# A change to a kernel

A Trainium2 kernel in raw Bass for eight cores. Each change is traced through the code before it is run; then its result is given, and at the end why.

## The inputs

From the reference program:

~~~python
D_MODEL = 1024
BATCH = 1
SEQ = 2048
DEPTH = 1
DN_HEADS = 4
DN_HEAD_DIM = 128
DN_WIDTH = DN_HEADS * DN_HEAD_DIM
CONV_WIDTH = 4
CHUNK = 64
DA_HEADS = 4
DA_QK_DIM = 64
DA_V_DIM = 2 * DA_QK_DIM
DA_WIDTH = DA_HEADS * DA_V_DIM
DA_QK_WIDTH = DA_HEADS * 2 * DA_QK_DIM
LAYER_INDEX = 0
LAMBDA_INIT = 0.8 - 0.6 * math.exp(-0.3 * LAYER_INDEX)
Q_BLOCK = 128
EPS = 1e-6
NEG_INF = -1e30
IN_SPLITS = (3 * DN_WIDTH, DN_WIDTH, DN_HEADS, DN_HEADS,
             DA_QK_WIDTH, DA_QK_WIDTH, DA_WIDTH, DA_WIDTH,
             D_MODEL, D_MODEL)
N_IN = sum(IN_SPLITS)
IN_SPLIT_IDX = [int(i) for i in np.cumsum(IN_SPLITS)[:-1]]
kernel_name = "hybrid_gdn_diffattn_gated_merge"
_drawn_inputs = setup_inputs
def setup_inputs(seed: int = 0) -> dict:
    key = jax.random.key(seed)
    ks = jax.random.split(key, 20)
    nrm = lambda k, shape, s: jax.random.normal(k, shape, jnp.float32) * s
    dt = jnp.exp(jax.random.uniform(ks[5], (DN_HEADS,), jnp.float32,
                                    math.log(1e-3), math.log(1e-1)))
    return {
        "x": nrm(ks[0], (BATCH, SEQ, D_MODEL), 1.0),
        "norm_w": 1.0 + nrm(ks[1], (D_MODEL,), 0.02),
        "w_in": nrm(ks[2], (D_MODEL, N_IN), D_MODEL ** -0.5),
        "conv_w": nrm(ks[3], (CONV_WIDTH, 3 * DN_WIDTH), CONV_WIDTH ** -0.5),
        "a_log": jnp.log(jax.random.uniform(ks[4], (DN_HEADS,), jnp.float32, 1.0, 16.0)),
        "dt_bias": dt + jnp.log(-jnp.expm1(-dt)),
        "dn_norm_w": 1.0 + nrm(ks[6], (DN_HEAD_DIM,), 0.02),
        "q_norm_w": 1.0 + nrm(ks[7], (DA_QK_DIM,), 0.02),
        "k_norm_w": 1.0 + nrm(ks[8], (DA_QK_DIM,), 0.02),
        "lambda_q1": nrm(ks[9], (DA_QK_DIM,), 0.1),
        "lambda_k1": nrm(ks[10], (DA_QK_DIM,), 0.1),
        "lambda_q2": nrm(ks[11], (DA_QK_DIM,), 0.1),
        "lambda_k2": nrm(ks[12], (DA_QK_DIM,), 0.1),
        "da_norm_w": 1.0 + nrm(ks[13], (DA_V_DIM,), 0.02),
        "w_out_a": nrm(ks[14], (DN_WIDTH, D_MODEL), DN_WIDTH ** -0.5),
        "w_out_b": nrm(ks[15], (DA_WIDTH, D_MODEL), DA_WIDTH ** -0.5),
        "w_out": nrm(ks[16], (D_MODEL, D_MODEL), D_MODEL ** -0.5),
    }
def setup_inputs(seed=0):
    import zlib
    import numpy as np
    out = dict(_drawn_inputs(seed))
    spreads = {}
    factors = {'norm_w': 3.575,
     'dn_norm_w': 27.694,
     'q_norm_w': 8.0,
     'k_norm_w': 8.0,
     'lambda_q1': 28.768,
     'lambda_k1': 43.231,
     'lambda_k2': 34.456,
     'da_norm_w': 35.109,
     'lambda_q2': 8.0}
    for name, (base, spread) in spreads.items():
        noise = np.random.default_rng([zlib.crc32(name.encode()), seed]).standard_normal(out[name].shape)
        drawn = base * np.exp(spread * noise) if base else spread * noise
        out[name] = __import__('jax').numpy.asarray(drawn.astype(out[name].dtype))
    for name, factor in factors.items():
        out[name] = (out[name] * factor).astype(out[name].dtype)
    return out
~~~

## The kernel

This version passes the check below. Parts that the changes do not touch are left out, as marked.

~~~python
from contextlib import ExitStack
import numpy as np
import concourse.bass as bass
from concourse import mybir
F32 = mybir.dt.float32
F32R = mybir.dt.float32r
BF16 = mybir.dt.bfloat16
ALU = mybir.AluOpType
ACT = mybir.ActivationFunctionType
AX_X = mybir.AxisListType.X
P = 128
CORES = 8
# ... lines 13 to 20 left out
TT = SEQ // P
OT = OWN // P
NB = 512
TG = SEQ // NB
# ... lines 25 to 43 left out
class Constants:
    MADE = ("ident", "tri_incl", "ident_b")
    def __init__(self, nc, k, ins, ctx):
        self.nc, self.k, self.ins = nc, k, ins
        sem = lambda n: ctx.enter_context(nc.semaphore("const_" + n))
# ... lines 49 to 58 left out
    def pool(self, pool):
# ... lines 60 to 64 left out
        nc.gpsimd.affine_select(out=k.ident[:, :], in_=k.ident[:, :], compare_op=ALU.not_equal, fill=1.0,
                                base=0, pattern=[[-1, P]], channel_multiplier=1).then_inc(s_made, 1)
        nc.gpsimd.affine_select(out=k.tri_incl[:, :], in_=k.tri_incl[:, :], compare_op=ALU.is_ge, fill=0.0,
                                base=0, pattern=[[1, P]], channel_multiplier=-1).then_inc(s_made, 1)
# ... lines 69 to 74 left out
class Stored:
    def __init__(self, nc, ctx):
        sem = lambda n: ctx.enter_context(nc.semaphore("stored_" + n))
        self.norm, self.v, self.convs = ([sem(f"{n}{i}") for i in range(2)] for n in ("keys_queries", "values", "convs"))
        self.rows = [sem(f"rows{i}") for i in range(4)]
# ... lines 80 to 83 left out
class Decay:
    V = ("bias", "neg", "abs", "max0", "one_plus", "g_pos", "g", "b_plus", "beta")
    A = ("exp_a", "exp_abs", "exp_b", "ln", "eg", "erest", "elast")
    def __init__(self, nc, k, ins, ctx, ps):
        self.nc, self.k, self.ins, self.ps = nc, k, ins, ps
        sem = lambda n: ctx.enter_context(nc.semaphore("dc_" + n))
        sb = lambda n, s: ctx.enter_context(nc.sbuf_tensor("dc_" + n, s, F32))
# ... lines 91 to 93 left out
        self.s_ld, self.s_v, self.s_a, self.s_mm, self.s_m = (sem(n) for n in ("loaded", "vector_done", "scalar_done", "summed", "masks"))
# ... lines 95 to 97 left out
    def pool_masks(self, pool):
# ... lines 99 to 102 left out
        nc.gpsimd.affine_select(out=gt[:, :], in_=gt[:, :], compare_op=ALU.is_gt, fill=0.0, base=0,
                                pattern=[[-1, P]], channel_multiplier=1).then_inc(self.s_m, 1)
# ... lines 105 to 150 left out
def pool_pair_mask(nc, k, pool, s_m, room):
# ... lines 152 to 154 left out
    nc.gpsimd.affine_select(out=not_up, in_=not_up, compare_op=ALU.is_gt, fill=NEG, base=0,
                            pattern=[[1, P]], channel_multiplier=-1).then_inc(s_m, 1)
# ... lines 157 to 159 left out
def phase_attn_proj(nc, k, ins, h_hi, h_lo, w_in, q_s, k_s, v_s):
# ... lines 161 to 163 left out
    PIECE = 2
# ... lines 165 to 175 left out
    with ExitStack() as ctx:
        const = Constants(nc, k, ins, ctx)
        sem = lambda n: ctx.enter_context(nc.semaphore("ap_" + n))
        sb = lambda n, s, d=F32: ctx.enter_context(nc.sbuf_tensor("ap_" + n, s, d))
# ... lines 180 to 216 left out
        def _(sp):
            def load_w(cat):
                for j in range(PIECES):
                    rows = slice(j * PIECE, (j + 1) * PIECE)
# ... lines 221 to 264 left out
        def _(pool):
# ... lines 266 to 278 left out
        def _(act):
# ... lines 280 to 344 left out
        def _(dve):
# ... lines 346 to 415 left out
        def _(pe):
            def transpose(n):
                m = order[n]
                pe.wait_ge(s_kn, m + 1)
                if m >= 2:
                    pe.wait_ge(s_lo, m - 1)
                for h in range(HEADS):
                    last = nc.tensor.transpose(psT[:, m % 2, h * P:(h + 1) * P], kn[:, m % 2, h * P:(h + 1) * P], k.ident[:, :])
                last.then_inc(s_tr, 1)
# ... lines 425 to 435 left out
            for n, (cat, t) in enumerate(tiles):
                rows = slice(t * P, (t + 1) * P)
# ... lines 438 to 449 left out
                for c in range(KT):
                    if n == first_of[cat] and c % PIECE == 0:
                        pe.wait_ge(s_wlo, cat * PIECES + c // PIECE + 1)
                    stat = (h_hi[:, c, rows], h_lo[:, c, rows])
# ... lines 454 to 468 left out
def phase_chan_proj(nc, k, h_hi, h_lo, w_in, a_s, qa_s, z_s, g_s):
# ... lines 470 to 501 left out
        for there, group in ((turn.new_weights, tiles), (turn.conv, convs), (turn.conv and (turn.own or turn.tile < HEADS), normed),
                             (not turn.conv, gate_rows), (not turn.own, kv_units), (turn.own, own_units)):
# ... lines 504 to 507 left out
    with ExitStack() as ctx:
        sem = lambda n: ctx.enter_context(nc.semaphore("cp_" + n))
        sb = lambda n, s, d=F32: ctx.enter_context(nc.sbuf_tensor("cp_" + n, s, d))
# ... lines 511 to 519 left out
        s_m = sem("mask_step")
# ... lines 521 to 523 left out
        s_w = k.s_chan
        s_whi, s_wlo, s_mm = sem("w_hi_ready"), sem("w_lo_ready"), sem("projected")
        s_tap3, s_conv, s_silu, s_tr = sem("last_tap"), sem("tap_added"), sem("activated"), sem("transposed")
# ... lines 527 to 532 stand in the diff
        tile_no = {(t.own, t.tile): p for p, t in enumerate(tiles)}
        def bank(turn, back=0, start=0):
            at = turn.lead - back + start
# ... lines 536 to 541 left out
        def _(sp):
# ... lines 543 to 547 left out
            sp.sem_clear(k.spent)
# ... lines 549 to 551 left out
            for u in range(len(turns) + LAG + 1):
# ... lines 553 to 558 left out
                if done.conv:
                    v = number(convs, done)
                    sp.wait_ge(s_out, v + 1)
                    dst = qa_s[done.tile] if done.own else a_s[done.tile, done.group * NB:(done.group + 1) * NB, :]
                    sp.dma_start(dst.rearrange("(b p) d -> p b d", p=P), out_t[:, v % 2, 0:done.width // P]).then_inc(s_st[v % 2], 16)
                else:
                    r = number(gate_rows, done)
                    sp.wait_ge(s_row, r + 1)
# ... lines 567 to 571 left out
        def _(pool):
            for m, turn in enumerate(normed):
                pool.wait_ge(s_ms, m + 1)
                if m >= 2:
                    pool.wait_ge(s_out, number(convs, normed[m - 2]) + 1)
                b = turn.width // P
                nc.gpsimd.tensor_tensor(rs[:, m % 2, 0:b], ss[:, m % 2, 0:b], k.minus_half[:, 0:b], ALU.pow).then_inc(s_rs, 1)
            pool_pair_mask(nc, k, pool, s_m, mask_room)
        @block.scalar
        def _(act):
# ... lines 582 to 608 left out
            def gate(turn):
# ... lines 610 to 613 left out
                if r < KV:
                    nc.scalar.activation(row[:, r % ROWS], bank(turn), ACT.Silu).then_inc(s_row, 1)
# ... lines 616 to 636 left out
        def _(dve):
# ... lines 638 to 642 left out
            def add_taps(turn):
                v = number(convs, turn)
                dve.wait_ge(s_tap3, v + 1)
                for i in range(HALO):
# ... lines 647 to 650 left out
                    part = acc[:, v % 2, start:turn.width]
                    nc.vector.scalar_tensor_tensor(part, bank(turn, back, start), taps[:, tap_tile(turn), TAPS - 1 - back:TAPS - back],
                                                   part, ALU.mult, ALU.add).then_inc(s_conv, 1)
            def norm_scale(turn):
# ... lines 655 to 658 left out
                nc.vector.tensor_reduce(ss[:, m % 2, 0:b], sq[:, m % 2, 0:turn.width].rearrange("p (b d) -> p b d", d=HEAD), AX_X,
                                        ALU.add).then_inc(s_ss, 1)
                dve.wait_ge(s_ss, m + 1)
                nc.vector.tensor_scalar(ss[:, m % 2, 0:b], ss[:, m % 2, 0:b], EPS, float(HEAD) if turn.own else 1.0,
                                        ALU.add, ALU.mult).then_inc(s_ms, 1)
            def write_out(turn):
# ... lines 665 to 668 left out
                if turn in normed:
# ... lines 670 to 672 left out
                    if not turn.own:
                        factor = key_rs[:, m % 2, 0:b]
                        nc.vector.tensor_tensor(factor, rs[:, m % 2, 0:b], k.sqrt_beta[:, turn.tile, turn.group * b:(turn.group + 1) * b],
                                                ALU.mult).then_inc(s_krs, 1)
# ... lines 677 to 680 left out
                nc.vector.tensor_tensor(out_t[:, v % 2, 0:b], src, factor[:, :, None].to_broadcast([P, b, HEAD]), ALU.mult).then_inc(s_out, 1)
            def gate(turn):
                r = number(gate_rows, turn)
                dve.wait_ge(s_tanh, r - KV + 1)
                nc.vector.tensor_scalar(row[:, r % ROWS], row[:, r % ROWS], 1.0, 0.5, ALU.add, ALU.mult).then_inc(s_row, 1)
# ... lines 686 to 701 left out
        def _(pe):
            def project(turn):
                if turn.new_weights:
                    pe.wait_ge(s_wlo, tile_no[turn.own, turn.tile] + 1)
                if turn.own and turn.no >= OWN_BANKS:
# ... lines 707 to 709 left out
                    elif number(gate_rows, old) < KV:
                        pe.wait_ge(s_row, number(gate_rows, old) + 1)
# ... lines 712 to 726 left out
            def transpose(turn):
                v = number(convs, turn)
                pe.wait_ge(s_silu, v + 1)
                if v >= 2:
                    pe.wait_ge(s_out, v - 1)
                for b in range(turn.width // P):
                    last = nc.tensor.transpose(psT[:, v % 2, b * P:(b + 1) * P], silu[:, v % 2, b * P:(b + 1) * P], k.ident[:, :])
                last.then_inc(s_tr, 1)
# ... lines 735 to 745 left out
def phase_delta(nc, k, ins, a_s, qa_s, z_s, q_s, k_s, v_s):
    Q = NB // P
    PASSES, LAST = TG, TG - 1
    GROUPS = 2
    PER = PASSES // GROUPS
    OWN0 = Q - OT
    STREAMS = range(HEADS)
    PK = HEADS * Q
# ... lines 754 to 764 stand in the diff
    at = lambda t, i: t // Q % PER * PK + i * Q + t % Q
    own = lambda t: t >= TT - OT
    with ExitStack() as ctx:
        sem = lambda n: ctx.enter_context(nc.semaphore("dl_" + n))
        sb = lambda n, s, d=F32: ctx.enter_context(nc.sbuf_tensor("dl_" + n, s, d))
# ... lines 770 to 772 left out
        K, KT_ = sb("K", [P, PASSES, HEADS, Q, P]), sb("KT", [P, PASSES, HEADS, Q, P])
        V = sb("V", [P, PER, HEADS, Q, P])
        early = k.early_loads
# ... lines 776 to 782 stand in the diff
        S, vn = sb("S", [P, HEADS, P]), sb("vn", [P, HEADS, P])
        DI = sb("DI", [P, HEADS, OT, P])
        ss, rr = sb("ss", [P, HEADS, OT]), sb("rr", [P, HEADS, OT])
        quarter = lambda ap, j: ap[:, j * GK // 4:(j + 1) * GK // 4, :].rearrange("p (h c) t -> p h c t", h=HEADS)
        Qt, Qd, Z, AT = (quarter(LT[0], j) for j in range(4))
# ... lines 788 to 792 left out
        psA = [ctx.enter_context(nc.psum_tensor(f"dl_psA{i}", [P, NB], F32)) for i in STREAMS]
        psB = [ctx.enter_context(nc.psum_tensor(f"dl_psB{i}", [P, NB], F32)) for i in STREAMS]
        ps = lambda n: (psB, psA)[n % 2]
        s_w, s_k, s_v = sem("weight_loaded"), [sem(f"k_loaded{n}") for n in range(PASSES)], [sem(f"v_loaded{n}") for n in range(PASSES)]
        s_q = sem("qz_loaded")
        s_zero, s_state, s_neg = sem("zeros_written"), sem("state_zeroed"), sem("neg_decay")
        s_lg0 = sem("log_decay_first_pass")
        s_lg, s_dt, s_d = sem("log_decay"), sem("decay_summed"), sem("decay")
# ... lines 801 to 806 stand in the diff
        s_ks, s_r, s_pv, s_vn, s_ps, s_S = sem("keys_state"), sem("residual"), sem("new_values"), sem("new_values_copied"), sem("state_product"), sem("state_added")
        s_tq, s_qt, s_aqk, s_at, s_o, s_oc = sem("queries_transposed"), sem("queries_copied"), sem("scores"), sem("scores_decayed"), sem("outputs"), sem("outputs_copied")
# ... lines 809 to 811 left out
        rows = lambda ap, n=Q: ap[:, None, :].to_broadcast([P, n, P])
        cols = lambda ap, n=Q: ap[:, :, None].to_broadcast([P, n, P])
        flat = lambda ap: ap.rearrange("p q t -> p (q t)")
        quad = lambda b: slice(b * BLK, (b + 1) * BLK)
        lowest, highest = slice(0, HALF), slice(HALF, P)
# ... lines 817 to 822 stand in the diff
        @block.sync
        def _(sp):
# ... lines 825 to 827 left out
            def load_v(n):
                if n >= PER:
# ... lines 830 to 835 stand in the diff
            load_k(1)
            with nc.allow_non_contiguous_dma(reason="one weight per partition, once"):
# ... lines 838 to 843 left out
            stored.wait(sp, stored.rows, stored.rows_end)
            sp.wait_ge(s_y6, PER)
# ... lines 846 to 850 left out
            sp.wait_ge(s_y6, PASSES)
# ... lines 852 to 857 left out
        def _(pool):
            def log_decay(n):
                for i in STREAMS:
                    pool.wait_ge(s_dt, upto(n - 1, i))
                    nc.gpsimd.tensor_tensor(Lg[:, i], rows(gt[:, :]), cols(k.g[:, i, n * Q:(n + 1) * Q]), ALU.mult).then_inc(s_lg, 1)
            def decay_own_keys():
                for i in STREAMS:
                    pool.wait_ge(s_tk, upto(LAST, i))
                    keys = K[:, LAST, i, OWN0:Q]
                    nc.gpsimd.tensor_tensor(keys, keys, cols(k.erest[:, i, TT - OT:TT], OT), ALU.mult).then_inc(s_kd, 1)
            k.s_stored.wait(pool, k.s_stored.convs, k.s_stored.convs_end)
# ... lines 869 to 874 stand in the diff
            log_decay(3)
            for i in STREAMS:
                pool.wait_ge(s_d, upto(LAST, i))
                nc.gpsimd.tensor_tensor(DI[:, i], LT[LAST // PER][:, span(LAST, i), :][:, OWN0:Q, :], rows(k.ident[:, :], OT), ALU.add).then_inc(s_di, 1)
            decay_own_keys()
            pool.wait_ge(s_q, 2 * HEADS * 16)
            for i in STREAMS:
                nc.gpsimd.tensor_tensor(Qd[:, i], Qt[:, i], cols(k.eg[:, i, TT - OT:TT], OT), ALU.mult).then_inc(s_qd, 1)
# ... lines 883 to 885 left out
            for i in STREAMS:
                pool.wait_ge(s_hi, i + 1)
                nc.gpsimd.tensor_tensor(lo[:, i], flat(oz[:, i]), hi[:, i].bitcast(F32), ALU.subtract).then_inc(s_lo, 1)
        @block.scalar
        def _(act):
            def copy(dst, src, scale=1.0):
                return nc.scalar.activation(dst, src, ACT.Copy, scale=scale)
            def prepare(n):
                for i in STREAMS:
                    act.wait_ge(s_dt, upto(n, i))
                    nc.scalar.activation(flat(LT[group(n)][:, span(n, i), :]), ps(n)[i][:, :], ACT.Exp).then_inc(s_d, 1)
                for i in STREAMS:
                    act.wait_ge(s_tk, upto(n, i))
                    copy(KT_[:, n, i].rearrange("p q t -> p (q t)"), ps(n)[i][:, :]).then_inc(s_kt, 1)
            def gather(n):
                act.wait_ge(s_lt, upto(n))
                if n >= PER:
# ... lines 903 to 908 stand in the diff
                copy(T5[quad(1), n % PER, :], a[j][quad(1), :])
                copy(T5[quad(3), n % PER, :], a[j + 1][quad(3), :]).then_inc(s_t5c, 1)
            def level5(n):
                (_, b), j = level_banks(n)
                g = group(n)
                act.wait_ge(s_y5, n + 1)
                copy(X[quad(1), span(n), 0:BLK], tiles32(b[j][quad(1), :]), -1.0)
                copy(Y[g][quad(2), span(n), quad(3)], tiles32(b[j + 1][quad(2), :]), -1.0)
                copy(Y[g][quad(0), span(n), quad(1)], tiles32(b[j][quad(0), :]), -1.0).then_inc(s_y5c, 1)
            def level6_first(n):
                (a, _), j = level_banks(n)
                act.wait_ge(s_t6, n + 1)
                for h in range(2):
                    last = copy(T6[highest, n % PER, h * NB:(h + 1) * NB], a[j + h][highest, :])
                last.then_inc(s_t6c, 1)
            def level6(n):
                (_, b), j = level_banks(n)
                g, k0 = group(n), n % PER * PK
                act.wait_ge(s_y6, n + 1)
                for h in range(2):
# ... lines 929 to 935 stand in the diff
                for i in STREAMS:
                    act.wait_ge(s_pv, t * HEADS + i + 1)
                    copy(vn[:, i], bankV(i), 1.0 if own(t) else k.erest[:, i, t:t + 1]).then_inc(s_vn, 1)
                if own(t):
                    for i in STREAMS:
                        act.wait_ge(s_o, (t - TT + OT) * HEADS + i + 1)
                        copy(oS[:, i, t - TT + OT], bankO(i)).then_inc(s_oc, 1)
                if t == LAST * Q:
                    for i in STREAMS:
                        act.wait_ge(s_tq, i + 1)
                        copy(QT[:, i].rearrange("p j c t -> p (j c t)"), psB[i][:, :]).then_inc(s_qt, 1)
# ... lines 947 to 955 left out
            for t in range(EARLY):
                state(t)
            levels(1)
            for t in range(EARLY, TT):
# ... lines 960 to 963 left out
            for i in STREAMS:
                act.wait_ge(s_oz, i + 1)
                copy(hi[:, i], flat(oz[:, i])).then_inc(s_hi, 1)
        @block.vector
        def _(dve):
            for i in STREAMS:
                nc.vector.tensor_tensor(Lg[:, i], rows(gt[:, :]), cols(k.g[:, i, 0:Q]), ALU.mult).then_inc(s_lg0, 1)
            nc.vector.memset(S[:, :, :], 0.0).then_inc(s_state, 1)
            nc.vector.tensor_scalar(neg_eg[:, :, :], k.eg[:, :, :], -1.0, None, ALU.mult).then_inc(s_neg, 1)
            dve.wait_ge(s_w, 16)
            def products(n):
                for i in STREAMS:
                    dve.wait_ge(s_g, upto(n, i))
                    if n == LAST:
                        dve.wait_ge(s_di, i + 1)
                    lt = flat(LT[group(n)][:, span(n, i), :])
# ... lines 980 to 1006 stand in the diff
                for b in range(2):
                    nc.vector.tensor_copy(X[quad(b), :, quad(b)], Xc[quad(b), :, :]).then_inc(s_place, 1)
                for b in (2, 3, 0, 1):
                    nc.vector.tensor_copy(Y[g][quad(b), :, quad(b)], Yc[quad(b), :, :]).then_inc(s_place, 1)
            def residual(t):
                n, q = t // Q, t % Q
                dve.wait_ge(s_v[n], HEADS * 16)
                for i in STREAMS:
                    dve.wait_ge(s_ks, t * HEADS + i + 1)
                    v = V[:, n % PER, i, q, :]
                    nc.vector.scalar_tensor_tensor(v, bankKS(i), neg_eg[:, i, t:t + 1], v, ALU.mult, ALU.add).then_inc(s_r, 1)
            def state(t):
                for i in STREAMS:
                    dve.wait_ge(s_ps, t * HEADS + i + 1)
                    nc.vector.scalar_tensor_tensor(S[:, i], S[:, i], k.elast[:, i, t:t + 1], bankS(i), ALU.mult, ALU.add).then_inc(s_S, 1)
# ... lines 1022 to 1048 stand in the diff
                if t == LAST * Q + 1:
                    for i in STREAMS:
                        dve.wait_ge(s_aqk, i + 1)
                        nc.vector.tensor_tensor(flat(AT[:, i]), psB[i][:, 0:OWN], flat(DI[:, i]), ALU.mult).then_inc(s_at, 1)
            for i in STREAMS:
                dve.wait_ge(s_sq, i + 1)
                nc.vector.tensor_reduce(ss[:, i], sq[:, i], AX_X, ALU.add).then_inc(s_ss, 1)
                dve.wait_ge(s_ss, i + 1)
                nc.vector.tensor_scalar(ss[:, i], ss[:, i], 1.0 / HEAD, EPS, ALU.mult, ALU.add).then_inc(s_ms, 1)
            for i in STREAMS:
                dve.wait_ge(s_rr, i + 1)
                nc.vector.tensor_tensor(on[:, i], oS[:, i], cols(rr[:, i], OT), ALU.mult).then_inc(s_on, 1)
            for i in STREAMS:
                dve.wait_ge(s_to, i + 1)
                dve.wait_ge(s_q, 2 * HEADS * 16)
                nc.vector.scalar_tensor_tensor(flat(oz[:, i]), psA[i][:, 0:OWN], dnw[:, 0:1], flat(Z[:, i]), ALU.mult, ALU.mult).then_inc(s_oz, 1)
# ... lines 1065 to 1067 left out
        def _(pe):
            def prepare(n):
                for i in STREAMS:
                    if n:
                        pe.wait_ge(s_lg, upto(n - 1, i))
                    else:
                        pe.wait_ge(s_lg0, i + 1)
                    if n >= 2:
                        pe.wait_ge(s_lt, upto(n - 2, i))
# ... lines 1077 to 1080 left out
                for i in STREAMS:
                    pe.wait_ge(s_k[n], HEADS * 16)
                    pe.wait_ge(s_d, upto(n, i))
# ... lines 1084 to 1086 left out
                for i in STREAMS:
                    pe.wait_ge(s_kt, upto(n, i))
                    for q in range(Q):
# ... lines 1090 to 1100 stand in the diff
                    last = nc.tensor.matmul(a[j + 1][quad(3), c], LT[g][quad(2), k0 + m, quad(3)], Xc[quad(2), k0 + m, :], start=True, stop=True)
                last.then_inc(s_t5, 1)
            def level5(n):
# ... lines 1104 to 1111 stand in the diff
                    nc.tensor.matmul(b[j][quad(1), c], y, t, start=True, stop=True)
                    nc.tensor.matmul(b[j + 1][quad(2), c], T5[quad(3), n % PER, c], Yc[quad(3), k0 + m, :], start=True, stop=True)
                    last = nc.tensor.matmul(b[j][quad(0), c], t, y, start=True, stop=True)
                last.then_inc(s_y5, 1)
            def level6_first(n):
                (a, _), j = level_banks(n)
                g, k0 = group(n), n % PER * PK
                pe.wait_ge(s_y5c, n + 1)
                if n % PER == 0:
# ... lines 1121 to 1127 stand in the diff
                g, k0 = group(n), n % PER * PK
                pe.wait_ge(s_t6c, n + 1)
                if n % PER == 0:
                    pe.wait_ge(s_place, 6 * g + 4)
                for m in range(PK):
                    f = slice(m * HALF, (m + 1) * HALF)
                    c = slice(m % (PK // 2) * HALF, (m % (PK // 2) + 1) * HALF)
# ... lines 1135 to 1141 stand in the diff
                n, q = t // Q, t % Q
                g = group(n)
                for i in STREAMS:
# ... lines 1145 to 1149 left out
                for i in STREAMS:
# ... lines 1151 to 1154 left out
                    nc.tensor.matmul(bankV(i), Y[g][:, at(t, i), :], V[:, n % PER, i, q, :], start=True, stop=True).then_inc(s_pv, 1)
# ... lines 1156 to 1168 left out
                if t == LAST * Q:
                    for i in STREAMS:
                        pe.wait_ge(s_qd, i + 1)
                        pe.wait_ge(s_y6c, PASSES)
                        for j, src in enumerate((Qt, Qd)):
                            for c in range(OT):
                                f = (j * OT + c) * P
                                last = nc.tensor.transpose(psB[i][:, f:f + P], src[:, i, c, :], k.ident[:, :])
                        last.then_inc(s_tq, 1)
                if t == LAST * Q + 1:
                    for i in STREAMS:
                        pe.wait_ge(s_qt, i + 1)
                        for c in range(OT):
                            last = nc.tensor.matmul(psB[i][:, c * P:(c + 1) * P], KT_[:, LAST, i, OWN0 + c, :], QT[:, i, 0, c, :], start=True, stop=True)
                        last.then_inc(s_aqk, 1)
            for n in range(PASSES):
                prepare(n)
            levels(0)
            for t in range(EARLY):
                state(t)
            pe.wait_ge(s_S, EARLY * HEADS)
            levels(1)
            for t in range(EARLY, TT):
                state(t)
            for i in STREAMS:
                pe.wait_ge(s_on, i + 1)
                for c in range(OT):
                    last = nc.tensor.transpose(psA[i][:, c * P:(c + 1) * P], on[:, i, c, :], k.ident[:, :])
                last.then_inc(s_to, 1)
class Early:
    HALF_KEYS = SEQ // 2
    def tiles(self, nc, all_phases, ctx):
        sb = lambda n, s, d=F32R: ctx.enter_context(nc.sbuf_tensor("early_" + n, s, d, side="right"))
        with ExitStack() as before:
# ... lines 1203 to 1209 stand in the diff
        self.q, self.q_low = sb("q", [P, HEADS, 2, OWN]), sb("q_low", [P, HEADS, 2, OWN])
        self.bias = sb("bias", [P, SEQ], BF16)
    def semaphores(self, nc, ctx):
        sem = lambda n: ctx.enter_context(nc.semaphore("early_" + n))
        self.s_k = [[sem(f"k{h}_half{x}_loaded") for x in range(2)] for h in range(HEADS)]
        self.s_q, self.s_b, self.s_bias, self.s_v = sem("q_loaded"), sem("bias_loaded"), sem("bias_copied"), [sem("v_loaded0"), sem("v_loaded1")]
    def load_keys(self, sp, k_s, h, tile):
        for x in range(2):
            keys = slice(x * self.HALF_KEYS, (x + 1) * self.HALF_KEYS)
            for part in range(2):
                sp.dma_start(tile[part * QK:(part + 1) * QK, :, keys].bitcast(F32),
                             k_s[part, h][:, keys].rearrange("(c r) t -> r c t", c=2)).then_inc(self.s_k[h][x], 16)
    def load_values(self, sp, v_s, h, tile):
        sp.dma_start(tile, v_s[:, h * HEAD:(h + 1) * HEAD].rearrange("(t p) n -> p t n", p=P)).then_inc(self.s_v[h % 2], 16)
    def load_queries(self, sp, q_s):
        for part, tile in ((0, self.q), (1, self.q_low)):
            for half in range(2):
                for c in range(2):
                    sp.dma_start(tile[half * QK:(half + 1) * QK, :, c, :].bitcast(F32),
                                 q_s[part, :, c * QK:(c + 1) * QK, :].rearrange("h r t -> r h t")).then_inc(self.s_q, 16)
    def load_bias(self, sp, key_bias, bias_in):
        sp.dma_start(bias_in, key_bias.to_broadcast([P, SEQ])).then_inc(self.s_b, 16)
class Ahead:
    RAW, GATES = 8, 4
    ROWS = [(name, j) for name, n in (("w_out_a", WIDTH // P), ("w_out_b", WIDTH // P), ("w_out", D_MODEL // P)) for j in range(n)]
    def __init__(self, nc, ctx):
        sb = lambda n, s, d=F32: ctx.enter_context(nc.sbuf_tensor("ahead_" + n, s, d))
        sem = lambda n: ctx.enter_context(nc.semaphore("ahead_" + n))
        self.rows = sb("rows", [P, self.RAW, D_MODEL])
# ... lines 1239 to 1242 left out
    def load_row(self, sp, ins, j):
        name, row = self.ROWS[j]
        sp.dma_start(self.rows[:, j % self.RAW, :], ins[name][row * P:(row + 1) * P, :]).then_inc(self.s_rows[j % self.RAW], 16)
# ... lines 1246 to 1248 left out
def phase_attention(nc, k, ins, q_s, k_s, v_s, z_s, g_s):
    GB = OT
    STEPS = HEADS * GB
# ... lines 1252 to 1254 left out
    blk = lambda b: TT - OT + b % GB
    chunks = lambda b: blk(b) // 4 + 1
    width = lambda b, c: min(NB, (blk(b) + 1) * P - c * NB)
    cu = lambda b, c: sum(chunks(x) for x in range(b)) + c
    CU = cu(STEPS, 0)
    CHUNKS = [(b, c) for b in range(STEPS) for c in range(chunks(b))]
    GROUPS = STEPS // GB
    S_RING, A_RING, W_RING, O_RING, G_RING = 2, 2, 4, 1, 2
    turns = []
    for b in range(STEPS + LAG):
        n_main, n_tail = (chunks(b) if b < STEPS else 0), (chunks(b - LAG) if b >= LAG else 0)
        for c in range(max(n_main, n_tail)):
            turns.append(dict(main=cu(b, c) if c < n_main else None, tail=cu(b - LAG, c) if c < n_tail else None,
                              step=b, begins=c == 0, ends=c == max(n_main, n_tail) - 1, out=None, group={}))
    for y in range(CU, CU + 10):
        turns.append(dict(main=None, tail=y, step=None, begins=False, ends=False, out=None, group={}))
    due = []
    for turn in turns:
        turn["factor_after_max"], turn["factor_after_combine"] = [], []
        if turn["begins"] and 1 <= turn["step"] <= STEPS:
            due = [(name, turn["step"] - 1) for name in ("fl", "L", "rL", "rc", "F")]
# ... lines 1276 to 1287 left out
    for b in range(STEPS):
# ... lines 1289 to 1298 left out
    with ExitStack() as ctx:
        sem = lambda n: ctx.enter_context(nc.semaphore("at_" + n))
        sb = lambda n, s, d=F32: ctx.enter_context(nc.sbuf_tensor("at_" + n, s, d))
# ... lines 1302 to 1320 left out
        psA = ctx.enter_context(nc.psum_tensor("at_psA", [P, A_RING, 4, P], F32))
# ... lines 1322 to 1334 left out
        def _(sp):
# ... lines 1336 to 1361 left out
        def _(pool):
            nc.gpsimd.memset(negf, 0.0).then_inc(s_cst, 1)
            pool.wait_ge(s_cst, 1)
            nc.gpsimd.affine_select(out=negf, in_=negf, compare_op=ALU.is_ge, fill=NEG, base=0,
                                    pattern=[[-1, P]], channel_multiplier=1).then_inc(s_cst, 1)
# ... lines 1367 to 1392 left out
        def _(act):
# ... lines 1394 to 1435 left out
        def _(dve):
# ... lines 1437 to 1538 left out
        def _(pe):
# ... lines 1540 to 1562 left out
            def transpose(y):
                b, c = CHUNKS[y]
                pe.wait_ge(s_cb, y + 1)
                pe.wait_ge(s_ev, y + 1)
                for j in range(width(b, c) // P):
                    last = nc.tensor.transpose(psA[:, y % A_RING, j, :], E[:, b % EBUF, 0, c * NB + j * P:c * NB + (j + 1) * P], k.ident[:, :])
                last.then_inc(s_tr, 1)
# ... lines 1570 to 1597 left out
def phase_output(nc, k, ins, g_s, out):
# ... lines 1599 to 1608 left out
    with ExitStack() as ctx:
        sem = lambda n: ctx.enter_context(nc.semaphore("out_" + n))
        sb = lambda n, s, d=F32: ctx.enter_context(nc.sbuf_tensor("out_" + n, s, d))
# ... lines 1612 to 1630 left out
        def _(sp):
# ... lines 1632 to 1647 left out
        def _(pool):
# ... lines 1649 to 1659 left out
        def _(act):
# ... lines 1661 to 1672 left out
        def _(dve):
# ... lines 1674 to 1697 left out
        def _(pe):
# ... lines 1699 to 1737 left out
        sb = lambda n, s, d=F32: ctx.enter_context(nc.sbuf_tensor(n, s, d))
# ... lines 1739 to 1755 left out
        sb = lambda n, s, d=F32: masks.enter_context(nc.sbuf_tensor(n, s, d))
# ... lines 1757 to 1796 left out
~~~

## The check

Each version is built for the chip and then run in the instruction-level simulator with its race detector on. The run must end, and the outputs must be finite and agree with the reference within bounds. A version can fail by a data race, a semaphore race, a deadlock, NaN or inf, wrong values, a read of memory that it has not written, or a refusal by the build. The simulator fills memory that was never written with NaN and refuses most reads of bytes that still belong to an earlier tile.

## Change 1, to the kernel above

~~~diff
--- before.py
+++ after.py
@@ -527,6 +527,7 @@
         s_sq, s_ss, s_ms, s_rs = sem("squared"), sem("summed"), sem("mean_ready"), sem("rnorm_ready")
         s_krs, s_out = sem("key_factor"), sem("out_ready")
         s_tanh, s_row, s_st, s_str = sem("tanh_ready"), sem("gate_ready"), k.s_stored.convs, k.s_stored.rows
+        k.chan_spent = range(s_m.num, s_row.num + 1)
         block = ctx.enter_context(nc.Block())
         w_v = w_in.rearrange("(c p) n -> p c n", p=P)
         weights = lambda turn: [t[:, turn.tile % RING] for t in ((own_hi, own_lo) if turn.own else (kv_hi, kv_lo))]
@@ -754,11 +755,10 @@
     GK = PER * PK
     BLK = 32
     HALF = P // 2
-    STEPS = BLK - 2
+    SUB = BLK // 2
+    STEPS = SUB - 2
     CHUNKS = range(TT)
     EARLY = PER * Q
-    AT_ONCE = 9
-    SHARE = -(-(STEPS - AT_ONCE) // EARLY)
     upto = lambda n, i=HEADS - 1: n * HEADS + i + 1
     group = lambda n: n // PER
     span = lambda n, i=None: slice(n % PER * PK, (n % PER + 1) * PK) if i is None else slice(n % PER * PK + i * Q, n % PER * PK + (i + 1) * Q)
@@ -776,7 +776,9 @@
         Y0, LT1, X, rows_in, Xc, A, T = early.dl
         LT, Y = [sb("LT0", [P, GK, P]), LT1], [Y0, sb("Y1", [P, GK, P])]
         Yc, T5 = early.dl_levels
-        term = sb("term", [P, BLK * BLK // 4])
+        term = sb("term", [P, 2 * SUB * SUB // 4])
+        T4 = sb("T4", [P, GK, BLK])
+        quad_rows, low_rows = sb("quad_rows", [P, P // BLK]), sb("low_rows", [P, 1])
         Lg = sb("Lg", [P, HEADS, Q, P])
         T6 = Lg[:, :, :, :].rearrange("p h q t -> p (h q t)").rearrange("p (n f) -> p n f", n=PER)
         bias_in = Lg[:, :, :, :].rearrange("p h q t -> p (h q t)")
@@ -801,6 +803,8 @@
         s_tk, s_kt, s_g, s_di, s_lt = sem("keys_transposed"), sem("keys_copied"), sem("products"), sem("decay_kept"), sem("products_decayed")
         s_rows, s_in, s_sub, s_fwd, s_out = sem("rows_gathered"), sem("blocks_in"), sem("blocks_started"), sem("substituted"), sem("blocks_out")
         s_place = sem("blocks_placed")
+        s_blank, s_low = sem("solve_tiles_zeroed"), sem("row_mask")
+        s_t4, s_t4c, s_y4, s_y4c = sem("level4_first"), sem("level4_first_copied"), sem("level4"), sem("level4_added")
         s_t5, s_t5c, s_y5, s_y5c = sem("level5_first"), sem("level5_first_copied"), sem("level5"), sem("level5_copied")
         s_t6, s_t6c, s_y6, s_y6c = sem("level6_first"), sem("level6_first_copied"), sem("level6"), sem("level6_copied")
         s_kd, s_qd = sem("keys_decayed"), sem("queries_decayed")
@@ -817,6 +821,8 @@
         bankKS, bankV, bankS = (lambda i, j=j: psA[i][:, j * P:(j + 1) * P] for j in range(3))
         bankO = lambda i: psB[i][:, 0:P]
         tiles32 = lambda ap: ap.rearrange("p (k t) -> p k t", t=BLK)
+        tiles16 = lambda ap: ap[:, 0:PK * SUB].rearrange("p (k t) -> p k t", t=SUB)
+        blocks16 = lambda ap: ap[:, :, :].rearrange("p i j -> p (i j)").rearrange("p (u r) -> p u r", u=2)[:, :, 0:SUB * BLK].rearrange("p u (i j) -> p u i j", j=BLK)[:, :, :, 0:SUB]
         tiles64 = lambda ap: ap.rearrange("p (k t) -> p k t", t=HALF)
         def level_banks(n):
             return (psA, psB), 2 * (n % PER)
@@ -830,6 +836,7 @@
                     sp.wait_ge(s_pv, ((n - PER + 1) * Q) * HEADS)
                 for i in STREAMS:
                     sp.dma_start(V[:, n % PER, i], a_s[HEADS + i, n * NB:(n + 1) * NB, :].rearrange("(q p) d -> p q d", p=P)).then_inc(s_v[n], 16)
+            sp.sem_clear(k.chan_spent)
             stored = k.s_stored
             stored.wait(sp, stored.convs, stored.keys_end)
             load_k(0)
@@ -869,6 +876,15 @@
             k.s_stored.wait(pool, k.s_stored.rows, k.s_stored.rows_end)
             nc.gpsimd.memset(Y[0][:, :, :], 0.0).then_inc(s_zero, 1)
             log_decay(1)
+            nc.gpsimd.memset(T[:, :, :], 0.0).then_inc(s_blank, 1)
+            nc.gpsimd.memset(T4[:, :, :], 0.0).then_inc(s_blank, 1)
+            nc.gpsimd.memset(quad_rows[:, :], -1.0).then_inc(s_low, 1)
+            pool.wait_ge(s_low, 1)
+            nc.gpsimd.affine_select(out=quad_rows[:, :], in_=quad_rows[:, :], compare_op=ALU.is_ge, fill=0.0, base=-SUB,
+                                    pattern=[[-BLK, P // BLK]], channel_multiplier=1).then_inc(s_low, 1)
+            pool.wait_ge(s_low, 2)
+            nc.gpsimd.affine_select(out=quad_rows[:, :], in_=quad_rows[:, :], compare_op=ALU.is_ge, fill=0.0, base=BLK - 1,
+                                    pattern=[[BLK, P // BLK]], channel_multiplier=-1).then_inc(s_low, 1)
             nc.gpsimd.memset(X[:, :, :], 0.0).then_inc(s_zero, 1)
             nc.gpsimd.memset(Y[1][:, :, :], 0.0).then_inc(s_zero, 1)
             log_decay(2)
@@ -903,6 +919,12 @@
                     act.wait_ge(s_in, group(n))
                 for b in range(P // BLK):
                     copy(rows_in[quad(b), span(n), :], LT[group(n)][quad(b), span(n), quad(b)]).then_inc(s_rows, 1)
+            def level4_first(n):
+                if n == 0:
+                    act.wait_ge(s_blank, 2)
+                    act.wait_ge(s_low, 4)
+                act.wait_ge(s_t4, n + 1)
+                copy(T4[:, span(n), 0:SUB], tiles16(psA[n % PER]), low_rows[:, 0:1]).then_inc(s_t4c, 1)
             def level5_first(n):
                 (a, _), j = level_banks(n)
                 act.wait_ge(s_t5, n + 1)
@@ -929,7 +951,7 @@
                     last = copy(Y[g][lowest, k0 + h * PK // 2:k0 + (h + 1) * PK // 2, highest], tiles64(b[j + h][lowest, :]), -1.0)
                 last.then_inc(s_y6c, 1)
             def levels(g):
-                for step in (level5_first, level5, level6_first, level6):
+                for step in (level4_first, level5_first, level5, level6_first, level6):
                     for n in range(g * PER, (g + 1) * PER):
                         step(n)
             def state(t):
@@ -980,27 +1002,37 @@
                     nc.vector.tensor_tensor(lt, ps(n)[i][:, :], lt, ALU.mult).then_inc(s_lt, 1)
             def blocks_in(g):
                 dve.wait_ge(s_rows, (g + 1) * PER * (P // BLK))
-                nc.vector.transpose(A[:, :, :], rows_in[:, :, :].rearrange("p k i -> p i k")).then_inc(s_in, 1)
+                nc.vector.transpose(A[:, 0:BLK, :], rows_in[:, :, :].rearrange("p k i -> p i k")).then_inc(s_in, 1)
                 dve.wait_ge(s_in, g + 1)
-                nc.vector.tensor_scalar(T[:, :, :], A[:, :, :], -1.0, None, ALU.mult).then_inc(s_sub, 1)
+                dve.wait_ge(s_blank, 1)
+                nc.vector.tensor_scalar(blocks16(T), blocks16(A), -1.0, None, ALU.mult).then_inc(s_sub, 1)
                 dve.wait_ge(s_sub, 2 * g + 1)
                 nc.vector.memset(T[:, :, :].rearrange("p i j -> p (i j)")[:, 0:BLK * BLK:BLK + 1], 1.0).then_inc(s_sub, 1)
                 dve.wait_ge(s_sub, 2 * g + 2)
             def substitute(g, j):
                 before = 2 * (g * STEPS + j - 1)
-                shape = [P, BLK - 1 - j, j]
-                part = term[:, 0:shape[1] * j].rearrange("p (i c) -> p i c", c=j)
+                shape = [P, 2, SUB - 1 - j, j]
+                part = term[:, 0:2 * shape[2] * j].rearrange("p (u i c) -> p u i c", u=2, c=j)
+                a, t = blocks16(A), blocks16(T)
                 dve.wait_ge(s_fwd, before)
-                nc.vector.tensor_tensor(part, A[:, j + 1:BLK, j:j + 1].to_broadcast(shape), T[:, j:j + 1, 0:j].to_broadcast(shape), ALU.mult).then_inc(s_fwd, 1)
+                nc.vector.tensor_tensor(part, a[:, :, j + 1:SUB, j:j + 1].to_broadcast(shape), t[:, :, j:j + 1, 0:j].to_broadcast(shape), ALU.mult).then_inc(s_fwd, 1)
                 dve.wait_ge(s_fwd, before + 1)
-                nc.vector.tensor_tensor(T[:, j + 1:BLK, 0:j], T[:, j + 1:BLK, 0:j], part, ALU.subtract).then_inc(s_fwd, 1)
+                nc.vector.tensor_tensor(t[:, :, j + 1:SUB, 0:j], t[:, :, j + 1:SUB, 0:j], part, ALU.subtract).then_inc(s_fwd, 1)
             def blocks_out(g):
                 dve.wait_ge(s_fwd, 2 * (g + 1) * STEPS)
                 if g:
                     dve.wait_ge(s_y5, PER)
-                nc.vector.transpose(Xc[:, :, :].rearrange("p k j -> p j k"), T[:, :, :].rearrange("p i j -> p j i")).then_inc(s_out, 1)
-                nc.vector.transpose(Yc[:, :, :].rearrange("p k i -> p i k"), T[:, :, :]).then_inc(s_out, 1)
-                dve.wait_ge(s_out, 2 * (g + 1))
+                nc.vector.transpose(Xc[:, :, :].rearrange("p k j -> p j k"), T[:, 0:BLK, :].rearrange("p i j -> p j i")).then_inc(s_out, 1)
+                nc.vector.transpose(Yc[:, :, :].rearrange("p k i -> p i k"), T[:, 0:BLK, :]).then_inc(s_out, 1)
+            def level4(n):
+                dve.wait_ge(s_y4, n + 1)
+                x, y = Xc[:, span(n), 0:SUB], Yc[:, span(n), SUB:BLK]
+                nc.vector.tensor_tensor(x, x, tiles16(psB[2 * (n % PER)]), ALU.add).then_inc(s_y4c, 1)
+                nc.vector.tensor_tensor(y, y, tiles16(psB[2 * (n % PER) + 1]), ALU.add).then_inc(s_y4c, 1)
+            def place(g):
+                for n in range(g * PER, (g + 1) * PER):
+                    level4(n)
+                dve.wait_ge(s_y4c, 2 * PER * (g + 1))
                 dve.wait_ge(s_zero, 2 + g)
                 if g:
                     dve.wait_ge(s_t6, PER)
@@ -1022,27 +1054,24 @@
             products(0)
             products(1)
             blocks_in(0)
+            dve.wait_ge(s_low, 3)
+            nc.vector.tensor_reduce(low_rows[:, :], quad_rows[:, :], AX_X, ALU.add).then_inc(s_low, 1)
             for j in range(1, STEPS + 1):
                 substitute(0, j)
-                if j == 10:
-                    products(2)
-                if j == 20:
-                    products(3)
+            products(2)
             blocks_out(0)
+            products(3)
             dve.wait_ge(s_neg, 1)
             dve.wait_ge(s_state, 1)
+            place(0)
             blocks_in(1)
-            for j in range(1, AT_ONCE + 1):
+            for j in range(1, STEPS + 1):
                 substitute(1, j)
-            j = AT_ONCE + 1
+            blocks_out(1)
             for t in range(EARLY):
                 residual(t)
-                for _ in range(SHARE):
-                    if j <= STEPS:
-                        substitute(1, j)
-                        j += 1
                 state(t)
-            blocks_out(1)
+            place(1)
             for t in range(EARLY, TT):
                 residual(t)
                 state(t)
@@ -1090,11 +1119,31 @@
                         kt = KT_[:, n, i, q, :]
                         last = nc.tensor.matmul(ps(n)[i][:, q * P:(q + 1) * P], kt, kt, start=True, stop=True)
                     last.then_inc(s_g, 1)
+            def level4_first(n):
+                g, k0 = group(n), n % PER * PK
+                pe.wait_ge(s_out, 2 * g + 1)
+                if g == 0:
+                    pe.wait_ge(s_lt, upto(PASSES - 1))
+                for m in range(PK):
+                    for b in range(P // BLK):
+                        last = nc.tensor.matmul(tiles16(psA[n % PER])[quad(b), m, :], LT[g][quad(b), k0 + m, quad(b)], Xc[quad(b), k0 + m, 0:SUB], start=True, stop=True)
+                last.then_inc(s_t4, 1)
+            def level4(n):
+                g, k0 = group(n), n % PER * PK
+                x, y = tiles16(psB[2 * (n % PER)]), tiles16(psB[2 * (n % PER) + 1])
+                pe.wait_ge(s_out, 2 * g + 2)
+                pe.wait_ge(s_t4c, n + 1)
+                for m in range(PK):
+                    for b in range(P // BLK):
+                        nc.tensor.matmul(x[quad(b), m, :], Yc[quad(b), k0 + m, :], T4[quad(b), k0 + m, 0:SUB], start=True, stop=True)
+                    for b in range(P // BLK):
+                        last = nc.tensor.matmul(y[quad(b), m, :], T4[quad(b), k0 + m, :], Yc[quad(b), k0 + m, SUB:BLK], start=True, stop=True)
+                last.then_inc(s_y4, 1)
             def level5_first(n):
                 (a, _), j = level_banks(n)
                 g, k0 = group(n), n % PER * PK
                 if n % PER == 0:
-                    pe.wait_ge(s_out, 2 * g + 1)
+                    pe.wait_ge(s_y4c, 2 * PER * (g + 1))
                 for m in range(PK):
                     c = slice(m * BLK, (m + 1) * BLK)
                     nc.tensor.matmul(a[j][quad(1), c], LT[g][quad(0), k0 + m, quad(1)], Xc[quad(0), k0 + m, :], start=True, stop=True)
@@ -1104,8 +1153,6 @@
                 (_, b), j = level_banks(n)
                 g, k0 = group(n), n % PER * PK
                 pe.wait_ge(s_t5c, n + 1)
-                if n % PER == 0:
-                    pe.wait_ge(s_out, 2 * g + 2)
                 for m in range(PK):
                     c = slice(m * BLK, (m + 1) * BLK)
                     t, y = T5[quad(1), n % PER, c], Yc[quad(1), k0 + m, :]
@@ -1121,7 +1168,7 @@
                     pe.wait_ge(s_place, 6 * g + 2)
                 for m in range(PK):
                     c = slice(m % (PK // 2) * HALF, (m % (PK // 2) + 1) * HALF)
-                    last = nc.tensor.matmul(a[j + 2 * m // PK][highest, c], LT[g][lowest, k0 + m, highest], X[lowest, k0 + m, :], start=True, stop=True)
+                    last = nc.tensor.matmul(a[j + 2 * m // PK][:, c], LT[g][:, k0 + m, :], X[:, k0 + m, :], start=True, stop=True)
                 last.then_inc(s_t6, 1)
             def level6(n):
                 (_, b), j = level_banks(n)
@@ -1135,7 +1182,7 @@
                     last = nc.tensor.matmul(b[j + 2 * m // PK][lowest, c], T6[highest, n % PER, f], Y[g][highest, k0 + m, highest], start=True, stop=True)
                 last.then_inc(s_y6, 1)
             def levels(g):
-                for step in (level5_first, level5, level6_first, level6):
+                for step in (level4_first, level4, level5_first, level5, level6_first, level6):
                     for n in range(g * PER, (g + 1) * PER):
                         step(n)
             def state(t):
@@ -1203,7 +1250,7 @@
             dl = lambda n, s: before.enter_context(nc.sbuf_tensor("dl_" + n, s, F32, side="right"))
             gk, blk = 2 * HEADS * TT // 4, 32
             self.dl_levels = dl("Yc", [P, gk, blk]), dl("T5", [P, 2, gk * blk // 2])
-            self.dl = dl("Y0", [P, gk, P]), dl("LT1", [P, gk, P]), dl("X", [P, gk, P // 2]),                 *(dl(n, [P, gk, blk]) for n in ("rows", "Xc", "A", "T"))
+            self.dl = dl("Y0", [P, gk, P]), dl("LT1", [P, gk, P]), dl("X", [P, gk, P // 2]),                 *(dl(n, [P, gk + extra, blk]) for n, extra in (("rows", 0), ("Xc", 0), ("A", 1), ("T", 1)))
         self.o_delta = all_phases.enter_context(nc.sbuf_tensor("early_o_delta", [P, HEADS, 2, OWN], F32R, side="right"))
         self.keys = [sb("keys0", [P, 2, SEQ]), sb("keys1", [P, 2, SEQ])]
         self.values = sb("values", [P, TT, HEAD], F32)
~~~

### Trace

1. Hunks in order.
 - Channel phase: `k.chan_spent = range(s_m.num, s_row.num + 1)`.
 - Constants: `SUB` = 16, `STEPS` = 14; `AT_ONCE` and `SHARE` removed.
 - Tiles: `term` 1024 B to 512 B per partition; new `T4` [P,32,32], `quad_rows` [P,4], `low_rows` [P,1].
 - Six semaphores added; views `tiles16` and `blocks16` added.
 - SP: `sp.sem_clear(k.chan_spent)`.
 - Pool: memsets of `T` and `T4`, and the row mask.
 - ACT: `level4_first`, psA[0..1] to `T4`.
 - DVE: substitution on two 16-blocks, final `s_out` wait removed, `level4` and `place` added, schedule changed.
 - PE: `level4_first`, `level4`, moved waits, full-height `level6_first`.
 - Early: `A` and `T` get 33 rows.

2. Does `blocks16` address the diagonal blocks? 33*32 = 1056 elements split into two halves of 528. Element 528 = 16*32+16, row 16, column 16. The slice 0:512 ends at 1040, inside 1056, and its last used element is 528+15*32+15 = 1023. Row 32 of `A`, which nobody writes, is not read. Free dimensions are [528,2],[32,16],[1,16]. That is three, and the Trainium skill's VectorE scalar-operand page describes the tensor-tensor layout as three 3-D patterns, so the operands fit.

3. Substitution. At j=1 the shape is [P,2,14,1]; at j=7 it is [P,2,8,7], 112 elements; at j=8 it is [P,2,7,8], also 112; at j=14 it is [P,2,1,14]. `term` holds 128. Waits for g=0: 0, 1, 2, 3 ... 26, 27, with 28 at `blocks_out(0)`. g=1 starts at `before` = 28. Each multiply waits for the prior subtract and each subtract for its multiply. Row i gets -A[i,c] minus the sum of A[i,j]T[j,c], the correct inverse of a 16-block.

4. Who writes the rest of `T`? Pool zeroes it all; DVE waits `s_blank` 1 before its first write. The lower-left 16-block stays zero in both groups, because only `blocks16(T)` and the diagonal 0:1024:33 are rewritten. Pool first waits for stored rows, so older stores are finished before `T` and `T4` are zeroed.

5. Row mask. The first select keeps p-32b-16 >= 0, the second 31+32b-p >= 0. Column b keeps -1 on rows 32b+16..32b+31; the reduction gives -1 exactly where p%32 >= 16. Pool waits 1 and 2 separate its dependent instructions, as the skill's GPSIMD page requires. DVE waits 3 before adding the fourth increment; ACT waits 4. No second increment can meet these waits.

6. Level-4 mathematics. The transposes give `Xc` = X and `Yc` = X transposed. PE computes (A X) for columns 0:16; ACT scales it to -A21 X11 on low rows and zero above. `Yc` as stationary yields X22(-A21 X11), added to zero in `Xc[:,span,0:16]`. The other product uses `T4` as stationary; columns 16:32 are zero from the memset, so only rows 0:16 receive the transposed block, in columns 16:32. Both signs and both positions are right.

7. Level-4 banks. n=0 and 1 write psA[0] and psA[1], 256 columns each. PE first waits `s_lt` upto(3)=16, after DVE's last reads of psA and psB in `products`. ACT reads after `s_t4`. PE `level4` uses psB[0,1], then psB[2,3], after `s_t4c`. DVE reads after `s_y4`. `level5_first` waits `s_y4c` 4 for g=0 and 8 for g=1, so neither psB nor `Xc`/`Yc` is reused early. For g=1 `s_S` 32 precedes psA writes, and `s_t4c` 3 comes from ACT after its group-0 psB copies.

8. Can the four 32-row tiles collide in one bank? The diagonals (b,b) write quadrant b each. The skill's PSUM page reports measured collisions for different row tiles in one bank and quadrant, but also quotes the vendor that different row tiles must not share a bank at once. Level 5 gives rows 0 and 2 separate banks. The measured rule lets this pass; the quoted one leaves a doubt about the checker. Every matmul is its own started group, so no partial sum can lose its bits.

9. Was the removed `dve.wait_ge(s_out, 2 * (g + 1))` needed? `place(0)` waits `s_y4`, which follows PE's wait on `s_out` 2. The transposes therefore finish before `level4` reads `Xc` and before `blocks_in(1)` rewrites `T`. For g=1, `blocks_out` waits `s_y5` 2, after PE's group-0 reads.

10. The `s_out` wait removed from `level5`: `s_y4c` comes later than both transposes, so `Yc` is covered.

11. Full-height `level6_first`. Its 64 columns use psA[j] for m=0..7 and psA[j+1] for m=8..15. Rows 64:128 of `X` come from the Pool memset; DVE waits `s_zero` before the `s_place` increments PE needs. They contribute zero against finite `LT`, so the upper outputs are unchanged. The new low outputs overwrite only level-5 values ACT copied before `s_y5c`. `X` reuse in group 1 is held by `s_t6` 2.

12. Deadlock. DVE runs `products(2)`, `blocks_out(0)`, `products(3)`, then `place(0)`. PE needs all products before level 4, and these precede DVE's wait for it. `products(3)` needs `s_di`; Pool reaches it with nothing depending on `place`. The second group is inverted before `residual(0)`, needing only `s_rows` and `s_y5`, which PE reaches before states. `place(1)` follows `state(7)`, which supplies `s_S` 32. The part of ACT's order that is left out holds gathers; with them before `levels(0)`, the printed waits give no cycle.

13. Does `sem_clear(k.chan_spent)` hit live semaphores? The range excludes the stored semaphores and `k.s_chan`, made elsewhere. The earlier `sp.sem_clear(k.spent)` has the same form at a phase start. If numbers were handed back immediately, the clear could race delta's increments; the allocator and phase boundary are left out. This stays an open risk.

14. Space. Left grows about 3.6 KiB plus small tiles, right by 256 B. Full totals cannot be formed. Moving `Lg` changes what its early DVE write overlays while stores drain; the channel layout is left out. Early loads into the right side wait `s_y6` 4, after all level-4 uses.

15. No printed line gives a definite failure. The riskiest new access is DVE's in-place add to `Xc`/`Yc`, closed by `s_y4` in and `s_y4c` out. Remaining doubts, in order: the semaphore clear, the shared bank of row tiles, and unseen space. The forecast is a pass.

Verdict before the run: it passes the check (chance of passing: 77 in 100).

### Result

The version passed the check.

## Why change 1 passed

A near version read memory that it had not written, or went out of bounds:

~~~text
RuntimeError: Attempt to read data for sbuf tensor dl_A (id: 62) accessed memory that's potentially conflicting with
  - cp_kv_hi (line 510, 
~~~

From that version to this one:

~~~diff
--- before.py
+++ after.py
@@ -528,4 +528,5 @@
         s_krs, s_out = sem("key_factor"), sem("out_ready")
         s_tanh, s_row, s_st, s_str = sem("tanh_ready"), sem("gate_ready"), k.s_stored.convs, k.s_stored.rows
+        k.chan_spent = range(s_m.num, s_row.num + 1)
         block = ctx.enter_context(nc.Block())
         w_v = w_in.rearrange("(c p) n -> p c n", p=P)
@@ -822,5 +823,5 @@
         tiles32 = lambda ap: ap.rearrange("p (k t) -> p k t", t=BLK)
         tiles16 = lambda ap: ap[:, 0:PK * SUB].rearrange("p (k t) -> p k t", t=SUB)
-        blocks16 = lambda ap: ap[:, :, :].rearrange("p i j -> p (i j)").rearrange("p (u r) -> p u r", u=2)[:, :, 0:SUB * BLK].rearrange("p u (i j) -> p u i j", j=BLK)
+        blocks16 = lambda ap: ap[:, :, :].rearrange("p i j -> p (i j)").rearrange("p (u r) -> p u r", u=2)[:, :, 0:SUB * BLK].rearrange("p u (i j) -> p u i j", j=BLK)[:, :, :, 0:SUB]
         tiles64 = lambda ap: ap.rearrange("p (k t) -> p k t", t=HALF)
         def level_banks(n):
@@ -836,4 +837,5 @@
                 for i in STREAMS:
                     sp.dma_start(V[:, n % PER, i], a_s[HEADS + i, n * NB:(n + 1) * NB, :].rearrange("(q p) d -> p q d", p=P)).then_inc(s_v[n], 16)
+            sp.sem_clear(k.chan_spent)
             stored = k.s_stored
             stored.wait(sp, stored.convs, stored.keys_end)
~~~

The delicate place is the view `blocks16`, which takes the two diagonal 16-blocks of each 32-block from a tile of 33*32 = 1056 elements per partition. The halves start at elements 0 and 528, that is row 0 column 0 and row 16 column 16. The closing `[:, :, :, 0:SUB]` keeps 16 columns of each 32-element stride, so the last element used is 528 + 15*32 + 15 = 1023. `nc.vector.transpose(A[:, 0:BLK, :], ...)` writes exactly elements 0 to 1023.

The near version lacks that slice. Its second half runs through 528 + 511 = 1039, so the read of `A` in `nc.vector.tensor_scalar(blocks16(T), blocks16(A), ...)` takes elements 1024 to 1039. They lie in row 32, which nothing writes. The message names `dl_A` against `cp_kv_hi`, a channel-phase tile; the message does not print the instruction, but this is the only printed read of `A` that leaves elements 0 to 1023, since `substitute` takes columns 1 to 14 of it. The other lines that differ only clear semaphores and touch no SBUF.

The rule comes from the message and the check: most reads of bytes that still belong to an earlier tile are refused.

The slice protects values too. Without it the negation also fills columns 0 to 15 of `T` rows 17 to 31, which `level4_first` and `level4` rely on being zero (wrong values, not run).

The trace in hindsight. The forecast was right. Step 2 decided it, with the end at 1023 and row 32 unread; step 4 closed the zero lower-left block.

Step 14 has one false number and one unsupported claim. "Left grows about 3.6 KiB plus small tiles": `T4` adds 4096 B and `term` drops 512 B, so 3584 B, 3.5 KiB. "Early loads into the right side wait `s_y6` 4": the first printed wait is `sp.wait_ge(s_y6, PER)`, value 2, and the loads behind it and behind the later `sp.wait_ge(s_y6, PASSES)` are left out.

Step 11 is false where it says that the low outputs "overwrite only level-5 values". `level5_first` writes only `quad(1)` and `quad(3)` of psA, so `quad(0)` of psA[0] and psA[1] still holds level-4 values. ACT copied those before `s_t4c`, so the overwrite is harmless.

Step 5 says that the Trainium skill's GPSIMD page requires the Pool waits. That page asks for a wait where an instruction reads partitions that a different core wrote, and here all three instructions cover the same 128 partitions, so each core reads its own.

The pass settles, for the check, the semaphore clear of step 13, the space and `Lg` overlay of step 14, and the shared bank of step 8. The vendor's wording on row tiles stays open for the chip. Steps 12, 13 and 14 rested partly on left-out lines.

To carry over. When a padded tile is regrouped so that a strided view reaches diagonal sub-blocks, compute the last flat element that the view touches and compare it with what the producer writes. Check also that the view's rows do not wrap into a block that must stay zero.
